# A change to a kernel

A Trainium2 kernel in Tile. Each change is traced through the code before it is run; then its result is given, and at the end why.

## The inputs

From the reference program:

~~~python
D_MODEL = 1024
BATCH = 1
SEQ = 1024
DEPTH = 2
DEC_BATCH = 8
DEC_SEQ = 1
PAST_LEN = 512
PAGE_SIZE = 128
N_MIXERS = 2
N_A_LAYERS = (DEPTH + 1) // 2
N_B_LAYERS = DEPTH // 2
CHUNK = 128
D_SGU = D_MODEL
SGU_GROUPS = 8
SGU_GROUP_DIM = D_SGU // SGU_GROUPS
N_HEADS = 8
HEAD_DIM = D_MODEL // N_HEADS
N_KV_HEADS = 2
KV_GROUP = N_HEADS // N_KV_HEADS
N_IDX_HEADS = 8
IDX_DIM = 64
TOPK_MAX = 256
Q_BLOCK = 128
Q_COLS = N_HEADS * HEAD_DIM
KV_COLS = N_KV_HEADS * HEAD_DIM
QI_COLS = N_IDX_HEADS * IDX_DIM
PROJ_B = Q_COLS + 2 * KV_COLS + QI_COLS + IDX_DIM + N_IDX_HEADS
D_FF = 2816
CONV_W = 3
ALPHA = (2 * DEPTH) ** 0.25
BETA = (8 * DEPTH) ** -0.25
LN_EPS = 1e-5
N_MOD = 6
kernel_name = 'hybrid_sgu_dsa_convglu_step'
~~~

The reference program's inputs, by name, type and shape:

~~~text
x_prompt: float32 [1, 1024, 1024]
x_sample: float32 [8, 1, 1024]
cache_k: float32 [1, 40, 128, 2, 128]
cache_v: float32 [1, 40, 128, 2, 128]
cache_kidx: float32 [1, 40, 128, 64]
state_conv: float32 [2, 8, 2, 2816]
page_table: int32 [8, 4]
c_prompt: float32 [1, 1024]
c_sample: float32 [8, 1024]
w_ada: float32 [2, 1024, 6144]
b_ada: float32 [2, 6144]
ln_g: float32 [2, 2, 1024]
ln_b: float32 [2, 2, 1024]
sgu_w_in: float32 [1, 1024, 2048]
sgu_b_in: float32 [1, 2048]
sgu_norm_g: float32 [1, 1024]
sgu_norm_b: float32 [1, 1024]
sgu_w_s: float32 [1, 8, 128, 128]
sgu_b_s: float32 [1, 8, 128]
sgu_w_out: float32 [1, 1024, 1024]
dsa_w_in: float32 [1, 1024, 2120]
dsa_w_out: float32 [1, 1024, 1024]
ffn_w_up: float32 [2, 1024, 5632]
ffn_conv_w: float32 [2, 3, 2816]
ffn_conv_b: float32 [2, 2816]
ffn_w_down: float32 [2, 2816, 1024]
~~~

## The kernel

This version passes the check below. Parts that the changes do not touch are left out, as marked.

~~~python
from collections import deque
from contextlib import ExitStack
import concourse.bass as bass
import concourse.tile as tile
from concourse import mybir
from concourse._compat import with_exitstack
F32 = mybir.dt.float32
F32R = mybir.dt.float32r
I32 = mybir.dt.int32
BF = mybir.dt.bfloat16
AF = mybir.ActivationFunctionType
OP = mybir.AluOpType
AX = mybir.AxisListType
D = 1024
KT = 8
NPT = 1024
NB = 8
T = NPT + NB
F = 2816
FT = 22
ALPHA = 4.0 ** 0.25
EPS = 1e-5
CH = [(0, 384), (384, 384), (768, 264)]
NEG = -1.0e30
BIG = 3.0e38
SCALE = 128 ** -0.5
KEEP_P = 256
KEEP_S = 128
NS = 513
SLOT = 1032
PUMP = (3, 4, 4)
PKV, PQ, PL = 7, 8, 2
PLAN = [("V1", "V", (2, 4)), ("A1", "A", (3, 5)), ("V2", "V", (7,)), ("A2", "A", (6, "s"))]
WV, WA = 2, 2
SPIN = [(1, 1), (3, 3), (2, 2), (1, 1)]
LAG = (3, 3, 3, 2, 2, 2, 2, 2)
U0 = 3
SAT = (6, 0)
QE = "GV"
KEEP = (3, 3)
# ... lines 41 to 46 stand in the diff
def hybrid_step(
    ctx: ExitStack, tc: tile.TileContext,
    x_prompt, x_sample, cache_k, cache_v, cache_kidx, state_conv, page_table, c_prompt, c_sample,
    w_ada, b_ada, ln_g, ln_b, sgu_w_in, sgu_b_in, sgu_norm_g, sgu_norm_b, sgu_w_s, sgu_b_s, sgu_w_out,
    dsa_w_in, dsa_w_out, ffn_w_up, ffn_conv_w, ffn_conv_b, ffn_w_down,
    y_prompt, y_sample, o_kp, o_vp, o_kip, o_ks, o_vs, o_kis, o_sgu, o_convp, o_convs,
):
    nc = tc.nc
    V, A, G, PE, SP = nc.vector, nc.scalar, nc.gpsimd, nc.tensor, nc.sync
    big = ctx.enter_context(tc.tile_pool(name="big", bufs=1))
    rpool = ctx.enter_context(tc.tile_pool(name="rp", bufs=1))
    tp = ctx.enter_context(tc.tile_pool(name="tp", bufs=1))
    wp = ctx.enter_context(tc.tile_pool(name="wp", bufs=4))
    raws = ctx.enter_context(tc.tile_pool(name="raws", bufs=3))
    sm = ctx.enter_context(tc.tile_pool(name="sm", bufs=1))
    dram = ctx.enter_context(tc.tile_pool(name="dram", bufs=1, space=bass.MemoryType.DRAM))
    psum = ctx.enter_context(tc.tile_pool(name="psum", bufs=4, space=bass.MemoryType.PSUM))
    BUFS = {"T": 13, "P": 2, "E": 2}
    def Tt(name, dt=F32, tag="T", n=SLOT):
# ... lines 66 to 73 stand in the diff
        mm(out, w[1], x[0], False, last)
    def mm3m(out, w, x, first, last):
        mm(out, w[0], x[0], first, False)
        mm(out, w[1], x[0], False, False)
        mm(out, w[0], x[1], False, last)
    def f(ap):
        return ap.bitcast(F32)
    def split(hi, lo, src, e_hi, e_lo):
        if e_hi == "A":
            A.activation(hi, src, AF.Copy)
        elif e_hi == "G":
            G.tensor_scalar(hi, src, 1.0, 0.0, op0=OP.mult, op1=OP.add)
        else:
            V.tensor_copy(hi, src)
        (V if e_lo == "V" else G).tensor_tensor(lo, src, f(hi), op=OP.subtract)
    def load_w(src, cols, pool=None, eng="GG"):
        n = KT * cols
        raw = raws.tile([128, SLOT], F32, name="raw", tag="raw")
        SP.dma_start(raw[:, :n].rearrange("p (k c) -> p k c", k=KT), src.rearrange("(k p) c -> p k c", p=128))
        if pool:
            hi, lo = Tt("whi", F32R, pool), Tt("wlo", F32R, pool)
        else:
            hi = wp.tile([128, SLOT], F32R, name="whi", tag="W")
            lo = wp.tile([128, SLOT], F32R, name="wlo", tag="W")
        split(hi[:, :n], lo[:, :n], raw[:, :n], eng[0], eng[1])
        return (hi[:, :n].rearrange("p (k c) -> p k c", k=KT), lo[:, :n].rearrange("p (k c) -> p k c", k=KT))
    def load_rows(src, pool=None, eng="GG"):
        raw = raws.tile([128, SLOT], F32, name="raw", tag="raw")
        SP.dma_start(raw[:, :1024], src)
        if pool:
            hi, lo = Tt("whi", F32R, pool[0]), Tt("wlo", F32R, pool[1])
        else:
            hi = wp.tile([128, SLOT], F32R, name="whi", tag="W")
            lo = wp.tile([128, SLOT], F32R, name="wlo", tag="W")
        split(hi[:, :1024], lo[:, :1024], raw[:, :1024], eng[0], eng[1])
        return hi, lo
    Hh = big.tile([128, KT, T], F32R, name="Hh")
    Hl = big.tile([128, KT, T], F32R, name="Hl")
    def load_half(src, j, eng):
        raw = raws.tile([128, SLOT], F32, name="raw", tag="raw")
        SP.dma_start(raw[:, :512].rearrange("p (k c) -> p k c", k=4),
                     src[512 * j:512 * j + 512, :].rearrange("(k p) c -> p k c", p=128))
        w = wp.tile([128, SLOT], F32R, name="wh", tag="W")
        split(w[:, 0:512], w[:, 512:1024], raw[:, :512], eng[0], eng[1])
        return [w[:, 512 * i:512 * i + 512].rearrange("p (k c) -> p k c", k=4) for i in range(2)]
    fq = deque()
    def pump(n=1):
        for _ in range(n):
            if fq:
                fq.popleft()()
    def drain():
        while fq:
            fq.popleft()()
    def dense(w, cols, c, tag="A"):
        c0, n = CH[c]
        b = bank(tag)
        for k in range(KT):
            mm3(b[:cols, :n], (w[0][:, k, :cols], w[1][:, k, :cols]), (Hh[:, k, c0:c0 + n], Hl[:, k, c0:c0 + n]),
                k == 0, k == KT - 1)
        return b
    def dense_half(w, j, c, b):
# ... lines 135 to 144 left out
    G.affine_select(out=ident, in_=ident, pattern=[[-1, 128]], compare_op=OP.is_equal, fill=0.0, base=0,
                    channel_multiplier=1)
    mhalf = sm.tile([128, 1], F32, name="mhalf")
    V.memset(mhalf, -0.5)
    def tr(out, in_):
        PE.transpose(out, in_, ident[:in_.shape[0], :in_.shape[0]])
# ... lines 151 to 168 left out
    for src in rows:
        starts.append(NPAR)
        NPAR += src.shape[0]
# ... lines 172 to 174 left out
    def load_params():
        r = 0
        for src in rows:
            n, s = src.shape[0], 0
            while s < n:
                m = min(n - s, 128 - r % 128)
                i = r // 128
                A.dma_start(PROW[r % 128:r % 128 + m, i * 128:(i + 1) * 128], src[s:s + m, :])
# ... lines 183 to 190 left out
    def ada_round(L, r, mk):
        st = {}
        def step(k):
            if k == 0:
                st["b"] = bank("B")
            rw = [mk(), mk()]
            for half in range(2):
                SP.dma_start(rw[half][:, :1024],
                             w_ada[L, k * 128:(k + 1) * 128, 2048 * r + 1024 * half:2048 * r + 1024 * half + 1024])
            for g in range(4):
                PE.matmul(st["b"][32 * g:32 * g + 32, :512], SCT[:, k, :], rw[g // 2][:, (g % 2) * 512:(g % 2 + 1) * 512],
                          start=(k == 0), stop=(k == KT - 1), skip_group_check=True)
        def fin():
            S = mk()
            A.activation(S[:, :512], st["b"], AF.Copy)
            b2 = bank("B")
            for j in range(4):
                tr(b2[:, j * 128:(j + 1) * 128], S[:, j * 128:(j + 1) * 128])
            bb = PAR[:, pBADA + L * 48 + 16 * r:pBADA + L * 48 + 16 * r + 16].rearrange("p (g j) -> p g j", j=4)
            mo = MOD[L][:, 16 * r:16 * r + 16, :].rearrange("p (g j) c -> p g j c", j=4)
            src = b2.rearrange("p (j g c) -> p g j c", j=4, g=4)
            for g in range(4):
                V.tensor_tensor(mo[:, g], src[:, g, :, 0:9], bb[:, g].unsqueeze(2).to_broadcast([128, 4, 9]), op=OP.add)
        out = [lambda k=k: step(k) for k in range(KT)]
        out.append(fin)
        return out
    def rawmk():
        return raws.tile([128, SLOT], F32, name="raw", tag="raw")
# ... lines 219 to 222 left out
    def fetch_x(c):
        for j in blocks_of(c):
            XT[j] = rawmk() if c == 0 else Tt("xt")
# ... lines 226 to 236 left out
    def half_load(k, hh):
        w = Tt("adaw", tag="P" if k in (2, 5) else "T")
# ... lines 239 to 241 left out
    def half_step(k, w, b):
        for g in range(4):
            PE.matmul(b[32 * g:32 * g + 32, :256], SCT[:, k, :], w[:, 256 * g:256 * g + 256], start=(k == 0), stop=(k == KT - 1),
                      skip_group_check=True)
    def half_end(hh, b):
        S = Tt("adas")
        A.activation(S[:, :256], b[:, :256], AF.Copy)
        b2 = bank("B")
        for j in range(2):
            tr(b2[:, j * 128:(j + 1) * 128], S[:, j * 128:(j + 1) * 128])
        bb = PAR[:, pBADA:pBADA + 16].rearrange("p (s h g j) -> p h j s g", s=2, h=2, g=2)[:, hh]
        mo = MOD[0][:, 0:16, :].rearrange("p (s h g j) c -> p h j s g c", s=2, h=2, g=2)[:, hh]
        src = b2[:, :256].rearrange("p (j s g c) -> p j s g c", j=2, s=2, g=2)
        for j in range(2):
            for i in range(2):
                V.tensor_tensor(mo[:, j, i], src[:, j, i, :, 0:9], bb[:, j, i].unsqueeze(2).to_broadcast([128, 2, 9]), op=OP.add)
# ... lines 258 to 299 left out
    def apply(c, k, b, af, R, lo="G"):
# ... lines 301 to 303 left out
        ht = sm.tile([128, 384], F32, name="ht", tag="ht", bufs=2)
# ... lines 305 to 310 left out
        (V if lo == "V" else G).tensor_tensor(Hl[:, k, c0:c0 + n], ht[:, :n], f(Hh[:, k, c0:c0 + n]), op=OP.subtract)
# ... lines 312 to 323 left out
    def norm_block(src, j, nt, tag="B"):
        n = ntok(j)
        bb = [bank(tag), bank(tag)]
        for k in range(KT):
            tr(bb[k // 4][:n, (k % 4) * 128:(k % 4 + 1) * 128], src(k))
# ... lines 329 to 334 left out
    def ln_steps(R, c, af, after=None, tag="B", tags="EP"):
        st = {}
        def t1(j):
            st[j] = rawmk() if j % 3 == 2 else Tt("n", tag=tags[j % 3])
# ... lines 339 to 345 left out
        if after:
            out.append(after)
# ... lines 348 to 360 left out
    aw.append([half_load(k, 1) for k in range(KT)])
# ... lines 362 to 382 left out
    def sgu_consts():
        ws = Tt("ws")
        SP.dma_start(ws[:, :1024].rearrange("p (g s) -> p g s", g=8), sgu_w_s[0].rearrange("g t s -> t g s"))
        G.affine_select(out=ws[:, :1024].rearrange("p (g s) -> p g s", g=8), in_=ws[:, :1024].rearrange("p (g s) -> p g s", g=8),
                        pattern=[[0, 8], [-1, 128]], compare_op=OP.is_ge, fill=0.0, base=0, channel_multiplier=1)
        for i in range(2):
            b = bank("B")
            for g in range(4):
                tr(b[:, g * 128:(g + 1) * 128], ws[:, (4 * i + g) * 128:(4 * i + g + 1) * 128])
# ... lines 392 to 406 left out
    PSC = [sm.tile([128, FT, NB], F32, name=f"PSC{l}") for l in range(2)]
    def conv_state(l):
        srow = Tt("srow")
        src = state_conv[l].rearrange("b j (f p) -> (b j f) p", p=128)
        SP.dma_start(srow[:, :256].rearrange("p (a c) -> p a c", c=128), src[0:256, :].rearrange("(a p) c -> p a c", p=128))
        SP.dma_start(srow[:96, 256:384], src[256:352, :])
# ... lines 413 to 419 left out
        def cw(j):
            return PAR[:, pCW + (l * 3 + j) * FT:pCW + (l * 3 + j + 1) * FT].unsqueeze(2).to_broadcast([128, FT, NB])
# ... lines 422 to 424 left out
        V.tensor_tensor(PSC[l], PSC[l], t2, op=OP.add)
        V.tensor_tensor(PSC[l], PSC[l], PAR[:, pCB + l * FT:pCB + (l + 1) * FT].unsqueeze(2).to_broadcast([128, FT, NB]),
# ... lines 427 to 463 left out
    fq.extend(ada_round(0, 1, lambda: Tt("adaw", tag="P")))
# ... lines 465 to 487 left out
    def vmix(j):
        if j == 8:
            g0, g1 = rawmk(), rawmk()
# ... lines 491 to 493 left out
            G.tensor_tensor(g0[:8, :D], g0[:8, :D], g1[:8, :D], op=OP.add)
            SP.dma_start(o_sgu[0, :, 0, :], g0[:8, :D])
        mix(j, NT[j])
    for j in range(9):
        if j < 8:
            fq.append(lambda j=j: vnorm(j) if j == 0 else None)
        fq.append(lambda j=j: (vnorm(j + 1) if j < 8 else None, vmix(j)))
    U = {}
    def product(m, c):
        c0, n = CH[c]
        V.tensor_tensor(VT[m][:, c0:c0 + n], VT[m][:, c0:c0 + n], U[m][:, c0:c0 + n], op=OP.mult)
    for i in range(8, 16):
        m = i - 8
        U[m] = Tt("U", tag="PPTT"[m % 4])
        for c in range(3):
            b = dense(pieces[i], 128, c)
            c0, n = CH[c]
            A.activation(U[m][:, c0:c0 + n], b[:, :n], AF.Gelu_apprx_tanh, bias=PAR[:, pSBI + m:pSBI + 1 + m])
            pump(2 if i < 12 else 1)
            if i > 11:
                product(m, c)
            if i == 15:
                for k in range(8):
                    split(Hh[:, k, c0:c0 + n], Hl[:, k, c0:c0 + n], VT[k][:, c0:c0 + n], "A", "V")
        if i == 11:
            drain()
            for c in range(3):
                for k in range(4):
                    product(k, c)
            fq.extend(ada_round(0, 2, rawmk))
        zload(i + 2)
    drain()
    for i in range(18, 24):
        zload(i)
    gate = gates(0, 2, "g02")
    t64 = {}
    def accumulate(R, dt, c, b, gate):
        gp, gs = gate
        c0, n = CH[c]
        npr = min(n, NPT - c0)
        V.scalar_tensor_tensor(R[c][:, dt, :npr], b[:, :npr], gp[:, dt:dt + 1], R[c][:, dt, :npr], op0=OP.mult, op1=OP.add)
        if n > npr:
            if dt == 0:
                t64[0] = sm.tile([128, KT, NB], F32, name="t64", tag="t64")
            V.tensor_tensor(t64[0][:, dt, :], b[:, npr:n], gs[:, dt, :], op=OP.mult)
            if dt == KT - 1:
                V.tensor_tensor(R[c][:, :, npr:n], R[c][:, :, npr:n], t64[0], op=OP.add)
    def out_proj(pcs, R, gate, af):
        for c in range(3):
            for dt in range(8):
                b = dense(pcs[dt], 128, c)
                accumulate(R, dt, c, b, gate)
                pump(2)
            fq.extend(ln_steps(R, c, af))
    af = affine(0, 3, 0)
    out_proj([pieces[16 + d] for d in range(8)], R, gate, af)
    def conv_glu(l, R, gate, tail_af, last, slow, prefetch=None):
        up = ffn_w_up[l]
        keep = KEEP[l]
        seven = l in SEVEN
        def last_t(ff):
            return ff < FT - 1 or keep == 3
# ... lines 556 to 562 stand in the diff
                return
            if s < 2:
                wl[ff, s] = load_w(up[:, s * F + ff * 128:s * F + (ff + 1) * 128], 128, pool="T" if ff == 1 else None)
            else:
                wl[ff, s] = load_rows(ffn_w_down[l, ff * 128:(ff + 1) * 128, :], pool=row_tags(ff), eng="AG" if seven and ff >= S0 else "GG")
        alast = sm.tile([128, 10, FT], F32, name="alast", tag="x2")
        gg = {}
        dq = deque()
        def down(grp, c, dt):
            c0, n = CH[c]
            b = bank("B")
            for i, ff in enumerate(grp):
                w = wl[ff, 2]
                mm3(b[:, :n], [x[:, dt * 128:(dt + 1) * 128] for x in w], [x[:, c0:c0 + n] for x in gg[ff]],
                    i == 0, i == len(grp) - 1)
            accumulate(R, dt, c, b, gate)
        def dpump(n):
            for _ in range(n):
                if dq:
                    dq.popleft()()
        tick = [0]
        def background():
            pump(2)
            tick[0] += 1
            if slow and not fq and tick[0] % 4 == 0:
                slow.popleft()()
        class Tile:
            pass
        tiles = {}
        def parts(ff):
            t = tiles[ff] = Tile()
            As, Cc = Tt("As", tag="E"), Tt("Cc", tag="P")
            gh, gl = Tt("gh", F32R), Tt("gl", F32R, "T" if last_t(ff) else "P")
            gg[ff] = (gh, gl)
            w0, w1, w2 = (PAR[:, pCW + (l * 3 + j) * FT + ff:pCW + (l * 3 + j) * FT + ff + 1] for j in range(3))
            cb = PAR[:, pCB + l * FT + ff:pCB + l * FT + ff + 1]
            def gate_part(c):
                c0, n = CH[c]
                npr = min(n, NPT - c0)
                b = dense(wl[ff, 0], 128, c)
                A.activation(As[:, c0:c0 + n], b[:, :n], AF.Copy)
                A.activation(Cc[:, c0:c0 + npr], b[:, :npr], AF.Identity, scale=w2, bias=cb)
                if n > npr:
                    V.scalar_tensor_tensor(Cc[:, NPT:T], b[:, npr:n], w2, PSC[l][:, ff, :], op0=OP.mult, op1=OP.add)
                for d, w in ((1, w1), (2, w0)):
                    a0 = max(c0, d)
                    V.scalar_tensor_tensor(Cc[:, a0:c0 + npr], As[:, a0 - d:c0 + npr - d], w, Cc[:, a0:c0 + npr],
                                           op0=OP.mult, op1=OP.add)
                A.activation(Cc[:, c0:c0 + n], Cc[:, c0:c0 + n], AF.Gelu_apprx_tanh)
            def up_part(c):
                c0, n = CH[c]
                b = dense(wl[ff, 1], 128, c)
                V.tensor_tensor(Cc[:, c0:c0 + n], b[:, :n], Cc[:, c0:c0 + n], op=OP.mult)
                split(gh[:, c0:c0 + n], gl[:, c0:c0 + n], Cc[:, c0:c0 + n], "A", "V")
            def finish():
                A.activation(alast[:, :, ff], As[:, 1022:1032], AF.Copy)
                if ff < FT - keep:
                    dq.extend(lambda c=c, dt=dt, ff=ff: down([ff], c, dt) for c in range(3) for dt in range(8))
            t.a, t.u, t.finish = gate_part, up_part, finish
        FB = {}
        def form(i, part, k):
            if (k, part) not in FB:
                FB[k, part] = Tt(f"F{k}{part}", F32R)
            return FB[k, part][:, i * TH:(i + 1) * TH]
        def form_steps():
            def X(i, j, k):
                return [f(x[:, 4 * i + k, j * TH:(j + 1) * TH]) for x in (Hh, Hl)]
            st = {}
            def sums(k):
                x11, x12, x21, x22 = (X(i, j, k) for i in range(2) for j in range(2))
                st[k] = rawmk()
                t1, t2, t4 = (st[k][:, i * TH:(i + 1) * TH] for i in range(3))
                V.tensor_tensor(t1, x12[0], x11[0], op=OP.subtract)
                V.tensor_tensor(t1, t1, x12[1], op=OP.add)
                V.tensor_tensor(t1, t1, x11[1], op=OP.subtract)
                V.tensor_tensor(t2, x22[0], t1, op=OP.subtract)
                V.tensor_tensor(t2, t2, x22[1], op=OP.add)
                G.tensor_tensor(t4, x21[0], t2, op=OP.subtract)
                G.tensor_tensor(t4, t4, x21[1], op=OP.add)
            def parts_of(k):
                form(0, 0, k), form(0, 1, k)
                split(FB[k, 0], FB[k, 1], st[k], "A", "V")
            def third(k):
                x12, x22 = X(0, 1, k), X(1, 1, k)
                d = sm.tile([128, 384], F32, name="d", tag="ht", bufs=2)[:, :TH]
                V.tensor_tensor(d, x22[0], x12[0], op=OP.subtract)
                V.tensor_tensor(d, d, x22[1], op=OP.add)
                V.tensor_tensor(d, d, x12[1], op=OP.subtract)
                split(Hh[:, k, TH:2 * TH], Hl[:, k, TH:2 * TH], d, "A", "V")
            return deque([lambda k=k, g=g: g(k) for k in range(4) for g in (sums, parts_of)] + [lambda k=k: third(k) for k in range(4)])
        raw_w, ops = {}, {}
        def wraw(ff, s):
            if ff < FT:
                t = raws.tile([128, SLOT], F32, name="raw", tag="raw")
# ... lines 657 to 694 stand in the diff
            u2 = sm.tile([128, 384], F32, name="u2", tag="ht", bufs=2)[:, :TH]
            w0, w1, w2 = (PAR[:, pCW + (l * 3 + j) * FT + ff:pCW + (l * 3 + j) * FT + ff + 1] for j in range(3))
            cb = PAR[:, pCB + l * FT + ff:pCB + l * FT + ff + 1]
            a, u, r = slice(0, TH), slice(TH, 2 * TH), slice(2 * TH, T)
            nr = NPT - 2 * TH
            def x(i, j):
                return [[H[:, 4 * i + k, j * TH:(j + 1) * TH] for k in range(4)] for H in (Hh, Hl)]
            def t(i):
                return [[form(i, part, k) for k in range(4)] for part in range(2)]
            def W(name):
                return ops[ff, name]
            def conv(c0, n, src, at):
                for d, w in ((1, w1), (2, w0)):
                    o = max(0, d - at)
                    V.scalar_tensor_tensor(Cc[:, c0 + o:c0 + n], src[:, at + o - d:at + n - d], w, Cc[:, c0 + o:c0 + n],
                                           op0=OP.mult, op1=OP.add)
# ... lines 711 to 755 stand in the diff
            conv(TH, TH, As, 2)
            gelu(u)
            V.scalar_tensor_tensor(Cc[:, 2 * TH:2 * TH + 1], As[:, TH + 1:TH + 2], w1, Cc[:, 2 * TH:2 * TH + 1], op0=OP.mult, op1=OP.add)
# ... lines 759 to 782 stand in the diff
            wload(*s)
        seq = [(ff, p) for ff in range(2) for p in ("a0", "a1", "u0", "u1")] + [(ff, p) for ff in range(2) for p in ("a2", "u2")] \
            + [(ff, p) for ff in range(2, S0 if seven else FT) for p in ("a0", "a1", "a2", "u0", "u1", "u2")]
        forms = form_steps() if seven else deque()
        for ff, p in seq:
            if ff not in tiles:
                parts(ff)
            if (ff, p) == (0, "a2"):
                drain()
            getattr(tiles[ff], p[0])(int(p[1]))
            dpump(4)
            background()
            if ff > 1 and forms:
                if len(forms) > 4 or (ff, p[0]) == (S0 - 1, "u") and p != "u0":
                    forms.popleft()()
                    if len(forms) < 4:
                        forms.popleft()()
            n = ff + 2 if ff == 0 else ff + 1
            if p == "a2" and ff != 1:
                if seven and n >= S0:
                    wraw(n, 0)
                else:
                    wload(n, 0)
            if p == "u2":
                if ff != 1:
                    if seven and n >= S0:
                        wraw(n, 1)
                    else:
                        wload(n, 1)
                if not seven or ff + 1 < S0:
# ... lines 813 to 822 stand in the diff
            slow.popleft()()
        if prefetch:
            prefetch()
        for c in range(3):
            for dt in range(8):
                down(list(range(FT - keep, FT)), c, dt)
                pump(2)
            if tail_af:
                fq.extend(ln_steps(R, c, tail_af, (lambda c=c: last(c)) if last else None, "A", "TT" if seven else "EE"))
            else:
                last(c)
        al = alast.rearrange("p t f -> p (t f)")
        b = bank("B")
        tr(b[:110, 0:128], al[:, 0:110])
        tr(b[:110, 128:256], al[:, 110:220])
        ao = Tt("ao")
        V.tensor_copy(ao[:110, :256], b[:110, :256])
        SP.dma_start(o_convp[l, 0].rearrange("j (f p) -> (j f) p", p=128), ao[0:44, 0:128])
        for s in range(NB):
            t = s + 2
            SP.dma_start(o_convs[l, s, 1].rearrange("(f p) -> f p", p=128),
                         ao[(t % 5) * 22:(t % 5) * 22 + 22, (t // 5) * 128:(t // 5 + 1) * 128])
    gate = gates(0, 5, "g05")
    slow = deque(x for r in range(3) for x in ada_round(1, r, rawmk))
    xsp = [dram.tile([128, KT, CH[c][1]], F32, name=f"xsp{c}") for c in range(3)]
    af_box = {}
    spilled = []
    def spill(c):
        SP.dma_start(xsp[c], R[c])
        spilled.append(c)
    class Lazy:
        def __iter__(self):
            if "v" not in af_box:
                af_box["v"] = affine(1, 0, 1)
            return iter(af_box["v"])
    dwin = dsa_w_in[0]
    dcols = [(2048, 72)] + [(1536 + 128 * i, 128) for i in range(4)] + [(1024 + 128 * i, 128) for i in range(4)] \
        + [(128 * i, 128) for i in range(8)]
    pcs = {}
    def dload(i):
        if i < len(dcols):
            o, n = dcols[i]
            pcs[i] = load_w(dwin[:, o:o + n], n, [None, None, "T", "T", "P"][i] if i < 5 else None, eng=QE if i >= 9 else "GG")
    conv_glu(0, R, gate, Lazy(), spill, slow, lambda: (dload(0), dload(1)))
    misc = Tt("misc")
    at = [0]
    def carve(n, p=128):
        v = misc[:p, at[0]:at[0] + n]
        at[0] += n
        return v
    cmin, m01, bits, pows = carve(128), carve(256), carve(31).bitcast(I32), carve(31)
    onec, rmask, rep, ET, PN = carve(1), carve(8), carve(128, 8), carve(128, 8), carve(128, 8)
    WI, OS8, WM = carve(64), carve(64), carve(8)
    QSI = sm.tile([64, 8, 32], F32, name="QSI", tag="x1")
    WI = WI.rearrange("p (b c) -> p b c", b=8)
    OS8 = OS8.rearrange("p (b c) -> p b c", b=8)
    V.memset(cmin, BIG)
    G.affine_select(out=cmin, in_=cmin, pattern=[[-1, 128]], compare_op=OP.is_ge, fill=-BIG, base=0, channel_multiplier=1)
    V.memset(m01[:, 0:128], 0.0)
    V.tensor_scalar(m01[:, 128:256], cmin, 0.0, NEG, op0=OP.is_lt, op1=OP.mult)
    V.memset(onec, 1.0)
# ... lines 884 to 888 left out
    G.affine_select(out=rv, in_=rv, pattern=[[-32, 4], [-8, 2]], compare_op=OP.is_ge, fill=0.0, base=0, channel_multiplier=1)
    G.affine_select(out=rv, in_=rv, pattern=[[32, 4], [8, 2]], compare_op=OP.is_ge, fill=0.0, base=7, channel_multiplier=-1)
# ... lines 891 to 894 left out
        G.affine_select(out=rr[:, :, e, :], in_=rr[:, :, e, :], pattern=[[0, 4], [1, 8]], compare_op=OP.is_equal, fill=0.0, base=0,
                        channel_multiplier=-1)
# ... lines 897 to 899 left out
    junk = Tt("junk", BF, n=2 * SLOT)
# ... lines 901 to 907 left out
    V.tensor_scalar(pidx, pidx, 32.0, iop, op0=OP.mult, op1=OP.add)
# ... lines 909 to 911 left out
    def gather(dst, src, s):
        G.indirect_dma_start(out=dst, out_offset=None, in_=src,
# ... lines 914 to 916 left out
    def ki_part(c):
# ... lines 918 to 922 left out
        V.tensor_tensor(KIl[0:64, c0:c0 + npr], b[0:64, :npr], f(KIh[0:64, c0:c0 + npr]), op=OP.subtract)
# ... lines 924 to 927 left out
    def ki_rows(c):
        jj = [j for j in blocks_of(c) if j < 8]
        m = len(jj)
        KWt = rawmk()[:, :m * 72].rearrange("p (a c) -> p a c", c=72)
# ... lines 932 to 937 left out
        if c == 2:
# ... lines 939 to 941 left out
            kis = rawmk()[:8, :64]
# ... lines 943 to 947 left out
    def qi_part(t, c):
# ... lines 949 to 954 left out
        V.tensor_tensor(QI[c][64:128, h0, :npr], b[0:64, :npr], f(QI[c][0:64, h0, :npr]), op=OP.subtract)
        V.tensor_tensor(QI[c][0:64, h1, :npr], b[64:128, :npr], f(QI[c][64:128, h1, :npr]), op=OP.subtract)
# ... lines 957 to 961 left out
    def S(b):
        if b not in Spk:
            Spk[b] = Tt(f"S{b}"), 0
# ... lines 965 to 970 left out
    def idx_steps(b):
        def step(h, s, n):
            p = bank("A" if b < 6 else "B")
            q = QI[b // 3][:, h, (b % 3) * 128:(b % 3 + 1) * 128]
            mm(p[:, :n], q, KIh[:, s:s + n], True, False)
            mm(p[:, :n], q, KIl[:, s:s + n], False, True)
            rl = raws.tile([128, SLOT], F32, name="raw", tag="raw")
            A.activation(rl[:, :n], p[:, :n], AF.Relu, scale=0.125)
            if h == 0:
                V.tensor_scalar(S(b)[:, s:s + n], rl[:, :n], WI[:, b, h:h + 1], None, op0=OP.mult)
            else:
                V.scalar_tensor_tensor(S(b)[:, s:s + n], rl[:, :n], WI[:, b, h:h + 1], S(b)[:, s:s + n], op0=OP.mult, op1=OP.add)
        def diag():
            V.tensor_tensor(S(b)[:, b * 128:], S(b)[:, b * 128:], cmin, op=OP.min)
        return [lambda h=h, s=s, n=n: step(h, s, n) for h in range(8) for s, n in segs(128 * (b + 1))] + [diag]
    def search(name, items, eng):
# ... lines 987 to 992 left out
        if eng == "V":
            def counts(c):
                for i, (_, x, n, W, K) in enumerate(items):
                    V.tensor_scalar(junkV[:n, :W], x, c if c == 0.0 else f(c[:n, i:i + 1]), 0.0, op0=OP.is_ge, op1=OP.add,
# ... lines 997 to 1019 left out
        else:
            def counts(c, scale):
                for i, (_, x, n, W, K) in enumerate(items):
                    A.activation(junkA[:n, :W], x, AF.Sign, bias=c if c == 0.0 else f(c[:n, i:i + 1]),
# ... lines 1024 to 1028 left out
            G.tensor_tensor(acc, cnt, lim, op=OP.subtract)
# ... lines 1030 to 1037 left out
            for i in range(30, -1, -1):
# ... lines 1039 to 1041 left out
                G.tensor_tensor(acc, cnt, lim, op=OP.subtract)
# ... lines 1043 to 1045 left out
        for i, (key, x, n, W, K) in enumerate(items):
# ... lines 1047 to 1049 left out
            lock.append(1)
            cum = Tt("cum", tag="E")
            if eng == "A":
                yield V.tensor_scalar(cum[:n, :W], x, f(ti), 0.0, op0=OP.is_gt, op1=OP.add, accum_out=ci)
                V.tensor_scalar(bi, ci, K - 0.5, si, op0=OP.is_ge, op1=OP.mult)
                V.tensor_tensor(ti, ti, bi, op=OP.add)
            yield V.tensor_scalar(cum[:n, :W], x, f(ti), 0.0, op0=OP.is_gt, op1=OP.add, accum_out=ci)
            V.tensor_scalar(ai, ci, -1.0, float(K), op0=OP.mult, op1=OP.add)
            eq = Tt("eq", tag="E")
            yield V.tensor_scalar(eq[:n, :W], x, f(ti), None, op0=OP.is_equal)
            yield V.tensor_tensor_scan(cum[:n, :W], onec[:n].to_broadcast([n, W]), eq[:n, :W], 0.0, op0=OP.mult, op1=OP.add)
            yield V.scalar_tensor_tensor(eq[:n, :W], cum[:n, :W], ai, eq[:n, :W], op0=OP.is_gt, op1=OP.mult)
            yield V.scalar_tensor_tensor(x, x, f(ti), eq[:n, :W], op0=OP.is_lt, op1=OP.add)
# ... lines 1063 to 1076 left out
    def sample_scores():
# ... lines 1078 to 1082 left out
        def pair(ss):
# ... lines 1084 to 1093 left out
            for i, s in enumerate(ss):
                r0, e = 32 * (s // 2), s % 2
                PE.matmul(st["p"][r0:r0 + 32, :512], QSI[:, s, :], kt[0:64, i * 512:(i + 1) * 512], start=(e == 0), stop=(e == 1),
                          skip_group_check=True)
        def end():
            SS = Spk[3][0][:, 512:1026]
            rl = rawmk()
            A.activation(rl[:, :512], st["p"], AF.Relu, scale=0.125)
            pn = bank("B")
            for s in range(NB):
                r0, e = 32 * (s // 2), s % 2
                PE.matmul(pn[r0:r0 + 32, :8], QSI[:, s, :], kiT, start=(e == 0), stop=(e == 1), skip_group_check=True)
# ... lines 1106 to 1120 left out
    def starts(key):
        ready.add(key)
        for name, eng, keys in PLAN:
            if key in keys and ready.issuperset(keys):
                items = [(k, S(k), 128, 128 * (k + 1), KEEP_P) if k != "s" else (k, Spk[3][0][:8, 512:512 + NS], 8, NS, KEEP_S)
                         for k in keys]
                sq[eng].append(search(name, items, eng))
    for i in range(2, 5):
        dload(i)
    for c in range(3):
# ... lines 1131 to 1141 left out
        fq.append(lambda c=c: ki_rows(c))
        for b in blocks_of(c):
            if 2 <= b < 8:
                fq.extend(idx_steps(b))
                fq.append(lambda b=b: starts(b))
# ... lines 1147 to 1150 left out
    ksr, vsr = rawmk()[:8, :256], sm.tile([8, 256], F32, name="vsr", tag="x2")
    def kv_rows(kf, keep, srow, o_p, o_s):
        dst = []
        def go(i):
            if i % 2 == 0:
                dst.append(Tt("KO", tag="E") if keep is None else Tt("VO"))
                if keep is not None:
                    keep.append(dst[-1])
# ... lines 1159 to 1173 left out
    for w in range(2):
        kf = [Tt("kf0", tag="P"), Tt("kf1", tag="P")]
        for kvh in range(2):
            i = 5 + 2 * w + kvh
            if w == 0:
                kh, kl = Tt("kh", F32R), Tt("kl", F32R)
                KTs.append((kh, kl))
            for c in range(3):
# ... lines 1182 to 1184 left out
                if w == 0:
                    G.tensor_scalar(kh[:, c0:c0 + n], kf[kvh][:, c0:c0 + n], 1.0, 0.0, op0=OP.mult, op1=OP.add)
                    G.tensor_tensor(kl[:, c0:c0 + n], kf[kvh][:, c0:c0 + n], f(kh[:, c0:c0 + n]), op=OP.subtract)
# ... lines 1188 to 1212 left out
    def start_units(src, chunks, out, depth):
        seq = [(i, j) for i in range(8) for j in range(2)]
        wt, bk = {}, {}
        def load(n):
            if n < 16:
                i, j = seq[n]
                wt[n] = load_half(src[:, i * 128:(i + 1) * 128], j, QE)
# ... lines 1220 to 1233 left out
    def mask(b):
        return m01[:, 128:256] if b == 0 else (m01 if b == 1 else S(b))
    def qk_head(b, h):
        W = 128 * (b + 1)
        if h == 0:
            qh, ql = Tt("qh", F32R, "P"), Tt("ql", F32R, "P")
            qv = [x[:, :1024].rearrange("p (h t) -> p h t", h=8) for x in (qh, ql)]
            split(qv[0], qv[1], Q[b // 3][:, :, (b % 3) * 128:(b % 3 + 1) * 128], "G", "G")
# ... lines 1242 to 1244 left out
        if W <= 384 and h % 4 < 2:
            L = sm.tile([128, 384], F32, name="L", tag="ht", bufs=2)
        else:
            L = wp.tile([128, SLOT], F32, name="L", tag="W")
        Lt[b, h] = L
        mx = sm.tile([128, 4], F32, name="mx", tag="mx", bufs=8)
        sg = segs(W)
# ... lines 1252 to 1256 left out
        A.activation(L[:, :W], L[:, :W], AF.Exp, bias=mx[:, len(sg) - 1:len(sg)], scale=-1.0, accum_out=mx[:, 3:4])
        V.reciprocal(mx[:, 3:4], mx[:, 3:4])
        G.tensor_scalar(L[:, :W], L[:, :W], mx[:, 3:4], 0.0, op0=OP.mult, op1=OP.add)
    def pv_head(b, h):
# ... lines 1261 to 1264 left out
        for k0 in range(0, b + 1, 4):
# ... lines 1266 to 1269 left out
            ph = rawmk()
# ... lines 1271 to 1275 left out
        if i == 3:
# ... lines 1277 to 1279 left out
            V.tensor_tensor(dl, ov, f(dh), op=OP.subtract)
    def sample_attention():
# ... lines 1282 to 1303 left out
        def scores(ss):
            if "p" not in st:
                st["p"] = bank("A")
            for v in range(2):
                for s in ss:
                    r0, first = 32 * (s // 2), s % 2 == 0 and v == 0
                    PE.matmul(st["p"][r0:r0 + 32, :512], qsa[:, s, v, :], st["kt", s][:, v * 512:(v + 1) * 512], start=first, stop=False,
                              skip_group_check=True)
        def softmax():
# ... lines 1313 to 1315 left out
            for s in range(NB):
                for v in range(2):
                    r0, e = 32 * (s // 2), s % 2
                    PE.matmul(pn[r0:r0 + 32, :8], qsa[:, s, v, :], knT[:, v, :], start=(e == 0 and v == 0), stop=(e == 1 and v == 1),
                              skip_group_check=True)
            for j in range(4):
                PE.matmul(p[32 * j:32 * j + 32, :512], ET[:, 32 * j:32 * j + 32], SS[:8, :512], start=False, stop=True,
                          skip_group_check=True)
# ... lines 1324 to 1334 left out
        def transposed():
# ... lines 1336 to 1338 left out
            st["PT"] = KT2[0]
            A.activation(st["PT"][:, :512], b, AF.Copy)
# ... lines 1341 to 1344 left out
        def values(ss):
# ... lines 1346 to 1354 left out
            for r in range(4):
                for s in ss:
                    PE.matmul(od(s), st["PT"][:, r * 128 + 32 * (s // 2):r * 128 + 32 * (s // 2) + 32], kc[s][:, r * 256:(r + 1) * 256],
                              start=(r == 0), stop=False, skip_group_check=True)
            for s in ss:
                PE.matmul(od(s), PN[:, 32 * (s // 2):32 * (s // 2) + 32], vsr, start=False, stop=True, skip_group_check=True)
        def end():
# ... lines 1362 to 1366 left out
            for i in range(4):
                bh, v = divmod(i, 2)
                for e in range(2):
                    src = b[:, i * 128:(i + 1) * 128].rearrange("p (j r) -> p j r", j=4)[:, e::2, 8 * e + 4 * v:8 * e + 4 * v + 4]
                    V.tensor_copy(OS8[:, 4 * v:4 * v + 4, 4 * bh + e:4 * bh + e + 3:2], src.rearrange("p j g -> p g j"))
            split(Hh[:, :, NPT:T], Hl[:, :, NPT:T], OS8, "A", "V")
# ... lines 1373 to 1384 left out
    def start_out(c):
        start_units(dwo, (c,), lambda dt, c, b: accumulate(R1, dt, c, b, gate12), 1)
        units.append(lambda: fq.extend(ln_steps(R1, c, af13, tags="EE")))
    heads = [(b, h) for b in range(8) for h in range(8)]
    late = deque()
    for i, (b, h) in enumerate(heads):
# ... lines 1391 to 1399 left out
        late.append((b, h))
# ... lines 1401 to 1428 left out
    def final(c):
        if c == 0:
            for i, src in enumerate((ln_g, ln_b)):
                gbt[i] = raws.tile([128, SLOT], F32, name="raw", tag="raw")
                SP.dma_start(gbt[i][:, :D], bass.AP(tensor=src.tensor, offset=src.offset + 3 * D, ap=[[0, 128], [1, D]]))
# ... lines 1434 to 1445 left out
        for j in blocks_of(c):
            fq.append(lambda j=j: go(j))
# ... lines 1448 to 1454 left out
def kernel(**inputs):
# ... lines 1456 to 1461 left out
    for name in _INS:
        a = _np.ascontiguousarray(inputs[name])
        arrays[f"in_{name}_dram"] = a
        args.append(nc.dram_tensor(f"in_{name}_dram", a.shape, mybir.dt.from_np(a.dtype), kind="ExternalInput").ap())
    for i, shape in enumerate(_OUTS):
        args.append(nc.dram_tensor(f"out_{i}_dram", shape, F32, kind="ExternalOutput").ap())
# ... lines 1468 to 1471 left out
~~~

## The check

Each version is built for the chip and then run in the instruction-level simulator with its race detector on. The run must end, and the outputs must be finite and agree with the reference within bounds. A version can fail by a data race, a semaphore race, a deadlock, NaN or inf, wrong values, a read of memory that it has not written, or a refusal by the build. The simulator fills memory that was never written with NaN and refuses most reads of bytes that still belong to an earlier tile. Tile gives a tile its slot at its first write; tiles of one tag take their slots in the order in which the code first writes them, while other ready work may be reordered; a deadlock over slots is found when the kernel is built. The race detector takes semaphore waits and drains, with what follows from them, as order. Queue order serves between TensorE's matmuls and transposes, except in the row-tile case below; on another engine it does not order a compute instruction's write after an earlier compute instruction's read, whatever the distance. It also counts as data races, when nothing orders them, two engines on one PSUM bank and 32-partition quadrant, reads included; two matmuls from different row tiles of one tiling mode into one bank and quadrant; and two Pool instructions in which different Q7 cores both read or both write the same 16 partitions, the cores being counted from each operand's start partition. A wait on an engine's compute instruction covers its earlier compute instructions. Most reads of SBUF or PSUM bytes last written under another tensor's name are refused, padding included.

## Change 1, to the kernel above

~~~diff
--- before.py
+++ after.py
@@ -41,6 +41,7 @@
 SEVEN = (1,)
 TH = 344
 S0 = 4
+DP = (0, 2, 2, 2, 3, 3, 3, 3, 3, 3, 0)
 HY = 640
 TB = (1, 4, 7)
 @with_exitstack
@@ -66,8 +67,12 @@
         return tp.tile([128, n], dt, name=name, tag=tag, bufs=BUFS[tag])
     def bank(tag="A"):
         return psum.tile([128, 512], F32, name="ps" + tag, tag="ps" + tag)
+    pin = [False]
+    def pinned(i):
+        if pin[0]:
+            tc.keep_in_program_order(i)
     def mm(out, l, r, start, stop):
-        PE.matmul(out, l, r, start=start, stop=stop)
+        pinned(PE.matmul(out, l, r, start=start, stop=stop))
     def mm3(out, w, x, first, last):
         mm(out, w[0], x[0], first, False)
         mm(out, w[0], x[1], False, False)
@@ -556,7 +561,7 @@
         def row_tags(ff):
             if not seven:
                 return "TT" if last_t(ff) else None
-            return "TT" if ff < 2 else ("PE" if ff == 2 else ("PT" if ff < FT - 2 else None))
+            return "TT" if ff < 2 else ("PE" if ff == 2 else ("PT" if ff < FT - 2 else "TT"))
         wl = {}
         def wload(ff, s):
             if ff >= FT:
@@ -657,38 +662,34 @@
                 SP.dma_start(t[:, :1024].rearrange("p (k c) -> p k c", k=KT),
                              up[:, s * F + ff * 128:s * F + (ff + 1) * 128].rearrange("(k p) c -> p k c", p=128))
                 raw_w[ff, s] = [t[:, 0:512], t[:, 512:1024]]
-        def operand(ff, g):
+        def sums(ff, g):
             if ff >= FT:
                 return
             (a11, a12), (a21, a22) = raw_w[ff, 0], raw_w[ff, 1]
-            def slot(name):
-                t = wp.tile([128, SLOT], F32R, name="ws", tag="W")
-                hi, lo = t[:, 0:512], t[:, 512:1024]
-                ops[ff, name] = [x.rearrange("p (k c) -> p k c", k=4) for x in (hi, lo)]
-                return hi, lo
-            todo = []
-            if g in (0, 2, 4, 5):
-                name, src = {0: ("A11", a11), 2: ("A12", a12), 4: ("A21", a21), 5: ("A22", a22)}[g]
-                todo.append((*slot(name), src))
+            sf = Tt("sf", tag="P") if ff > S0 else rawmk()
+            x, y = sf[:, 0:512], sf[:, 512:1024]
+            if g == 1:
+                G.tensor_tensor(x, a21, a22, op=OP.add)
+                G.tensor_tensor(y, x, a11, op=OP.subtract)
             else:
-                sf = Tt("sf", tag="P") if ff > S0 else rawmk()
-                x, y = sf[:, 0:512], sf[:, 512:1024]
-                if g == 1:
-                    G.tensor_tensor(x, a21, a22, op=OP.add)
-                    G.tensor_tensor(y, x, a11, op=OP.subtract)
-                else:
-                    G.tensor_tensor(x, a11, a21, op=OP.subtract)
-                    G.tensor_tensor(y, a12, a22, op=OP.subtract)
-                    G.tensor_tensor(y, y, x, op=OP.add)
-                todo += [(*slot(f"S{g}"), x), (*slot(f"S{g + 1}"), y)]
-            for hi, lo, src in todo:
-                split(hi, lo, src, "A", "G")
+                G.tensor_tensor(x, a11, a21, op=OP.subtract)
+                G.tensor_tensor(y, a12, a22, op=OP.subtract)
+                G.tensor_tensor(y, y, x, op=OP.add)
+            raw_w[ff, f"S{g}"], raw_w[ff, f"S{g + 1}"] = x, y
+        def operand(ff, name):
+            if ff >= FT:
+                return
+            src = raw_w[ff, int(name[1]) - 1][int(name[2]) - 1] if name[0] == "A" else raw_w[ff, name]
+            t = wp.tile([128, SLOT], F32R, name="ws", tag="W")
+            hi, lo = t[:, 0:512], t[:, 512:1024]
+            ops[ff, name] = [x.rearrange("p (k c) -> p k c", k=4) for x in (hi, lo)]
+            split(hi, lo, src, "A", "G")
         def half_product(b, w, xs, first, last=True):
             for k in range(4):
                 x = [x[k] for x in xs]
                 for n, (i, j) in enumerate(((0, 0), (0, 1), (1, 0))):
-                    PE.matmul(b[:, :TH], w[i][:, k, :], x[j], start=first and k == 0 and n == 0, stop=last and k == 3 and n == 2,
-                              skip_group_check=True)
+                    pinned(PE.matmul(b[:, :TH], w[i][:, k, :], x[j], start=first and k == 0 and n == 0, stop=last and k == 3 and n == 2,
+                                     skip_group_check=True))
         def seven_tile(ff):
             Cc, X = Tt("Cc", tag="E"), Tt("X", tag="E")
             As, p5 = X[:, 0:TH + 2], X[:, TH + 2:2 * TH + 2]
@@ -711,45 +712,49 @@
             def gelu(s):
                 A.activation(Cc[:, s], Cc[:, s], AF.Gelu_apprx_tanh)
             def ends(s):
-                split(gg[ff][0][:, s], gg[ff][1][:, s], Cc[:, s], "A", "G")
+                split(gg[ff][0][:, s], gg[ff][1][:, s], Cc[:, s], "A", "V")
             def step(n):
-                dpump((0, 4, 4, 4, 4, 4, 4, 0)[n - 1])
+                dpump(n)
                 background()
             ba = bank("A")
             half_product(ba, W("A11"), x(0, 0), True)
             A.activation(u2, ba[:, :TH], AF.Copy)
+            step(DP[0])
             be = bank("A")
             half_product(be, W("A11"), x(0, 2), True)
-            step(1)
+            step(DP[1])
+            operand(ff, "S3")
             bb = bank("A")
             half_product(bb, W("S1"), t(0), True)
             A.activation(p5, bb[:, :TH], AF.Copy)
-            step(2)
-            operand(ff, 3)
+            step(DP[2])
+            operand(ff, "S4")
+            wraw(ff + 1, 0)
             bd = bank("A")
             half_product(bd, W("S2"), t(1), True)
             V.tensor_tensor(u2, bd[:, :TH], u2, op=OP.add)
-            step(3)
-            wraw(ff + 1, 0)
-            operand(ff, 4)
+            step(DP[3])
+            operand(ff, "A21")
             half_product(ba, W("A12"), x(1, 0), False)
             A.activation(Cc[:, a], ba[:, :TH], AF.Identity, scale=w2, bias=cb)
             V.tensor_copy(As[:, 0:2], ba[:, TH - 2:TH])
             conv(0, TH, ba, 0)
             gelu(a)
+            step(DP[4])
             half_product(be, W("A12"), x(1, 2), False)
             A.activation(Cc[:, 2 * TH:NPT], be[:, :nr], AF.Identity, scale=w2, bias=cb)
             V.scalar_tensor_tensor(Cc[:, NPT:T], be[:, nr:TH], w2, PSC[l][:, ff, :], op0=OP.mult, op1=OP.add)
             conv(2 * TH, nr, be, 0)
             A.activation(alast[:, :, ff], be[:, nr - 2:TH], AF.Copy)
-            step(4)
-            operand(ff, 5)
+            step(DP[5])
+            operand(ff, "A22")
             wraw(ff + 1, 1)
             bc = bank("A")
             half_product(bc, W("S3"), [[H[:, k, u] for k in range(4)] for H in (Hh, Hl)], True)
             V.tensor_tensor(p5, bc[:, :TH], p5, op=OP.add)
-            step(5)
-            operand(ff + 1, 0)
+            step(DP[6])
+            operand(ff + 1, "A11")
+            sums(ff + 1, 1)
             half_product(bb, W("S4"), x(1, 1), False)
             V.tensor_tensor(As[:, 2:TH + 2], bb[:, :TH], u2, op=OP.add)
             A.activation(Cc[:, u], As[:, 2:TH + 2], AF.Identity, scale=w2, bias=cb)
@@ -759,24 +764,28 @@
             V.scalar_tensor_tensor(Cc[:, 2 * TH:2 * TH + 2], As[:, TH:TH + 2], w0, Cc[:, 2 * TH:2 * TH + 2], op0=OP.mult, op1=OP.add)
             gelu(r)
             G.tensor_tensor(p5, p5, u2, op=OP.add)
-            step(6)
-            wload(ff, 2)
+            step(DP[7])
+            operand(ff + 1, "S1")
             bg = bank("A")
             half_product(bg, W("A21"), x(0, 2), True)
-            step(7)
-            operand(ff + 1, 1)
+            step(DP[8])
+            operand(ff + 1, "S2")
             half_product(bc, W("A22"), t(2), False)
             V.tensor_tensor(u2, bc[:, :TH], u2, op=OP.add)
-            half_product(bg, W("A22"), x(1, 2), False)
             gg[ff] = (Tt("gh", F32R), Tt("gl", F32R))
             V.tensor_tensor(Cc[:, u], p5, Cc[:, u], op=OP.mult)
             ends(u)
             V.tensor_tensor(Cc[:, a], u2, Cc[:, a], op=OP.mult)
             ends(a)
+            step(DP[9])
+            for i in ([ff] if ff < FT - 2 else (() if ff == FT - 2 else (ff - 1, ff))):
+                wload(i, 2)
+            half_product(bg, W("A22"), x(1, 2), False)
             V.tensor_tensor(Cc[:, r], bg[:, :TH], Cc[:, r], op=OP.mult)
             ends(r)
-            step(8)
-            operand(ff + 1, 2)
+            step(DP[10])
+            operand(ff + 1, "A12")
+            sums(ff + 1, 3)
             if ff < FT - keep:
                 dq.extend(lambda c=c, dt=dt, ff=ff: down([ff], c, dt) for c in range(3) for dt in range(8))
         for s in ((0, 0), (0, 1), (1, 0), (1, 1), (0, 2)):
@@ -813,10 +822,16 @@
                     wload(ff + 1, 2)
                 tiles[ff].finish()
         if seven:
-            for i in range(3):
-                operand(S0, i)
+            operand(S0, "A11")
+            sums(S0, 1)
+            operand(S0, "S1")
+            operand(S0, "S2")
+            operand(S0, "A12")
+            sums(S0, 3)
+            pin[0] = True
             for ff in range(S0, FT):
                 seven_tile(ff)
+            pin[0] = False
         dpump(100)
         drain()
         while slow:
~~~

### Trace

1. The hunks, in order.
 - Constants: `DP` is added, eleven down counts.
 - `pinned` and `mm`: a matmul emitted while `pin[0]` is true goes to `tc.keep_in_program_order`.
 - `row_tags`: in the seven layer, rows 20 and 21 move from tag W (4 slots) to two T slots (13 in all).
 - `operand` is split in two. `sums` fills `sf` (raw for tile 4, otherwise P, 2 slots), and `operand` writes one W slot.
 - `half_product`: its matmuls are pinned.
 - `seven_tile`: operands, `wraw`, downs and `wload(ff, 2)` move, `ends` puts its low part on V, and the second `bg` half comes later.
 - Prologue: `A11`, sums 1, `S1`, `S2`, `A12`, sums 3, then `pin[0] = True` around the loop over tiles 4 to 21.

2. W slots. Tile 4 begins with A11, S1, S2, A12, four of four.
 - S3 is emitted after both A11 products, S4 after S1's, A21 after S2's, and A22 after both A12 products.
 - Next A11 follows S3's product, next S1 follows S4's, and next S2 follows A21's.
 - Next A12 follows the moved `half_product(bg, W("A22"), x(1, 2), False)`.
 Each needed slot has its last reader earlier in the code. W alone holds no cycle.

3. Names and values. S1 = a21+a22 and S2 = S1-a11 come from `sums(.,1)`; S3 = a11-a21 and S4 = a12-a22+S3 come from `sums(.,3)`. Every name is put into `raw_w` before an `operand` looks it up. At ff = 21 both functions return on `ff >= FT`. In the prologue raws holds raw(4,0), raw(4,1) and sf1; `S1` and `S2` read sf1 before sf3 is written, so sf3 can take its slot. The arithmetic matches the removed block.

4. New operands. The low part in `ends` becomes a V subtract with SBUF source and destination, legal on V. `bg` accumulates A21 and then A22, with the start flag only on its first matmul. The matmuls between go to other banks of the A and B tags, so they do not clear its bits.

5. Length of `dq` on entry to the pinned loop. Each `finish` adds 3 x 8 = 24 downs; each seq step runs `dpump(4)` before `finish`.
 - After (0,u2): 24.
 - (1,a2) leaves 20, (1,u2) leaves 16, and finish(1) makes 40.
 - Tile 2: six steps pop 24, leaving 16; finish(2) makes 40.
 - Tile 3: likewise 40.
 `drain()` at (0,a2) empties `fq`, not `dq`. The loop is entered with 16 downs of row 2 and 24 of row 3.

6. Pops inside a seven tile. `DP` sums to 24, and the cumulative counts at steps 0 to 9 are 0, 2, 4, 6, 9, 12, 15, 18, 21, 24. So a tile takes 40 down to 16 and its end restores 40 while ff < 19. The backlog of 16 does not shrink while ff < 19. The old table (0, 4 six times, 0) also popped 24, but those matmuls were not pinned: a ready down from later in the code could move ahead and free its row. This resolves the count against the passing code.

7. Does P hold in tile 4? Rows 2 and 3 have `whi` in P by "PE" and "PT". At `sums(5, 1)` 15 downs are popped, so row 2 has one left and both P slots are taken. sf1(5) waits. The next product, `half_product(bb, W("S4"), x(1, 1), False)`, does not need it. `step(DP[7])` reaches 18 pops, frees whi(2), and sf1(5) is written. S1(5) and S2(5) read it, and then whi(4) takes that slot.

8. E in tile 4. Row 2's `wlo` sits in one of the two E slots until pop 16. X takes the other at `p5`, so Cc waits. Do its banks stop the PE queue? ba and be stay held, bd is released by the `u2` add, and bb by the add into `As`, which lies in X. bc takes bd's bank and bg takes bb's. The downs of step 7 use tag B, so they are reached and the E slot is freed. No cycle closes here.

9. P at the end of tile 4. `sums(5, 3)` calls `Tt("sf", tag="P")`. Live are whi(3), with 16 downs of row 3 left, and whi(4), whose 24 downs have not begun. That makes three tiles for two slots. First-write order in the tag is sf1(5), whi(4), sf3(5), so sf3(5) cannot precede whi(4). It waits for whi(3).

10. When is whi(3) released? Its sixteenth remaining down is popped in tile 5 once the cumulative count passes 15, in `step(DP[7])`. Before that in tile 5 stands `half_product(bc, W("S3"), ...)`, between `step(DP[5])` with 12 pops and `step(DP[6])` with 15. W("S3") is split from `raw_w[5, "S3"]`, which is sf3(5).
 The circle is: the bc matmul needs S3(5); S3(5) needs sf3(5); sf3(5) needs the slot of whi(3); whi(3) needs downs emitted after the bc matmul. Both sides are pinned, the downs through `mm3` and `mm` inside the loop, the product through `half_product`. Program order forbids passing them.

11. Could another slot release earlier? whi(4) needs row 4's downs, which come after row 3's in the deque. sf1(5) has already given its slot to whi(4). Neither breaks the circle.

12. T for completeness. FB holds 8, gg(3) 2, wlo(3) 1 and gg(4) 2, making 13, so wlo(4) also waits for row 3's downs. Its reader comes after those downs, so T alone would pass. At the tail gg(21) follows FB's last read, `t(2)`, and rows 20 and 21 then fit. The raw slot behind row 4 is held meanwhile, which adds pressure only.

13. Weighing. Values, operand legality, W slots and `bg` accumulation close. The P circle is present on every schedule that honours the pins, because its counts are fixed by the code. It is a cycle over slots, found while the kernel is built, before any race could be observed. The remaining doubt is how strictly `keep_in_program_order` binds; by its name and use it orders these matmuls. The forecast is a deadlock at tile 5's S3 product.

Verdict before the run: it deadlocks (chance of passing: 12 in 100).

### Result

The version deadlocked.

~~~text
DeadlockException: Deadlock detected!
Tile d_19137 (needed by I-19138, InstTensorTensor from kernel.py::653) is waiting for a slot of tag 'ht' of pool 'sm' (bufs=2); all of that tag's slots are held by d_19077, d_19083.
Tile Cc_18803 (needed by I-18832, InstActivation from kernel.py::609) is waiting for a slot of tag 'P' of pool 'tp' (bufs=2); all of that tag's slots are held by whi_18433, whi_18797.
Tile psA_19029 (needed by I-19030, InstMatmult from kernel.py::75) is waiting for a slot of tag 'psA' (without tag= or offset=, a tile's tag is its name) of pool 'psum' (bufs=4); all of that tag's slots are held by psA_18806, psA_18864, psA_18918, psA_18976.
Tile raw_19167 (needed by I-19168, InstTensorTensor from kernel.py::675) is waiting for a slot of tag 'raw' (without tag= or offset=, a tile's tag is its name) of pool 'raws' (bufs=3); all of that tag's slots are held by raw_18974, raw_19149, raw_19155.
Tile ws_19161 (needed by I-19162, InstActivation from kernel.py::88) is waiting for a slot of tag 'W' of pool 'wp' (bufs=4); all of that tag's slots are held by whi_18791, wlo_18792, ws_19152, ws_19158.
If the tiles on a line above must be live at the same time, raise bufs= for their tag or give some of them another tag.
  line 1483, in kernel: with _tile.TileContext(nc, schedule_with_timeline_sim=True) as tc:
~~~

## Trying a fix

The build stops on tile 3, ahead of the circle in step 10. Cc_18803 waits for a P slot held by whi_18433 and whi_18797, rows 2 and 3. Tile 3 enters with 40 downs and pops 24: 16 of row 1 and 8 of row 2. Row 2's other 16 are emitted in tile 4, where `pin[0] = True` holds them behind its first product. That product needs a psA bank, but psA_18806, 18864, 18918 and 18976 belong to tile 3's first four parts, and the first waits for Cc. psA_19029 is the fifth. The ht, raw and W lines follow from this. A repair must emit row 2's last 16 downs before the pin. That leaves 24, which also opens steps 9 and 10: `DP` then finishes row 3 before `wload(4, 2)`.

~~~diff
--- before.py
+++ after.py
@@ -829,4 +829,5 @@
             operand(S0, "A12")
             sums(S0, 3)
+            dpump(16)
             pin[0] = True
             for ff in range(S0, FT):
~~~

Unpinned, row 2's downs need only tag B banks and can free whi_18433 for Cc. Each seven tile then pops exactly the previous row, so P holds sf1(5) and whi(3), later whi(4) and sf3(5). T peaks at 8 + 2 + 1 + 2 = 13 when gg is written, with no spare slot. Rows 20 and 21 fit after FB is released. The remaining risk is a tight T or raw slot near the tail, or a race hidden by the deadlock. Chance of passing: 77 in 100.

The patched version passed the check.

The run confirms that moving row 2's last 16 downs ahead of the pin clears the deadlock; the patched version was not run on a chip. The patch cures the fault and keeps the pins. It gives up the backlog of 16: row 2's last 16 downs leave tile 4, the last 16 downs of each row from 3 to 18 move one tile earlier, and tile 20 has none left between its products. "A repair must emit row 2's last 16 downs before the pin" is too strong: the message also names more slots or another tag. A larger `dpump(4)` count in tile 3 would be another place for those downs. More slots or another tag were not run.

"Each seven tile then pops exactly the previous row" holds for tiles 4 to 19; tiles 20 and 21 find `dq` empty.

## Why change 1 failed

Two rules decide the case. Tiles of one tag are first written in code order, so a late tile 3 cannot be passed in its bank tag by tile 4. And `tc.keep_in_program_order` bars a pinned down from passing a pinned product before it, as the result bears out. Before the change the matmuls were unpinned, so a ready down written inside tile 4 could go ahead of that tile's first product and free row 2's slot.

On a chip. The build stops while the instructions are being ordered, so no program exists and nothing reaches a chip.

The trace in hindsight. The outcome was right, but the circle named was not the reported one. Step 5 decided it: 16 downs of row 2 enter the pinned loop, but the trace never asked what tile 3 still needs from P.

Step 7, "frees whi(2), and sf1(5) is written", is false: the downs of `step(DP[7])` are never reached, and tile 3's `Cc` stands ahead in P. Step 8, "so they are reached and the E slot is freed", is false too: those pinned downs stand behind the `ba` product, which never gets its bank. Step 13, "a deadlock at tile 5's S3 product", is false: the order stops in tile 3.

Steps 9 and 10 recount correctly (12 pops before the product, 16 needed) as a second circle, which no run showed. The patched version lacks it: entering with 24, tile 4 pops all of row 3. The result settles the doubt in step 13 whether the pins bind.

To carry over. When matmuls are pinned to program order, list every tile of earlier unpinned work that still waits for a slot, and check that no release it needs comes from a deferred matmul emitted inside the pinned region.
